# A change to a kernel

A Trainium2 kernel in Tile. Each change is traced through the code before it is run; then its result is given, and at the end why.

## The inputs

From the reference program:

~~~python
D_MODEL = 1024
BATCH = 1
SEQ = 512
DEPTH = 2
N_A_LAYERS = DEPTH // 2
N_B_LAYERS = DEPTH - N_A_LAYERS
EXPAND = 2
D_A = EXPAND * D_MODEL
POOL_WINDOWS = (2, 4, 8, 16)
N_POOL_GROUPS = len(POOL_WINDOWS)
POOL_GW = D_A // N_POOL_GROUPS
ATTN_PAIRS = ((128, 1), (512, 4), (2048, 16))
N_GROUPS = len(ATTN_PAIRS)
N_HEADS = 16
HEAD_DIM = D_MODEL // N_HEADS
D_B = N_HEADS * HEAD_DIM
BLK = 128
DN_ALPHA = (2 * DEPTH) ** 0.25
DN_BETA = (8 * DEPTH) ** -0.25
LN_EPS = 1e-5
NEG_INF = -1e30
DEPTH_2 = 1
MIX_W = 1024
CONV_K = 3
CONV_GROUPS = 8
HEAD_DIM_2 = 64
N_KV = 4
HPG = N_HEADS // N_KV
KV_W = N_KV * HEAD_DIM_2
L_CMP = 32
STRIDE_CMP = 16
CMP_HIDDEN = 128
L_SEL = 64
N_SEL_BLOCKS = 16
WINDOW = 512
Q_BLOCK = 16
CHUNK = 128
GM_GROUPS = 8
GM_GW = MIX_W // GM_GROUPS
N_BRANCH = 3
EPS = 1e-6
NEG = -1e30
A_OFF = 0
A_COLS = 4 * MIX_W
B_OFF = A_OFF + A_COLS
B_COLS = 2 * MIX_W + 6 * KV_W + 3 * N_HEADS
C_OFF = B_OFF + B_COLS
C_COLS = 3 * MIX_W
G_OFF = C_OFF + C_COLS
def setup_inputs(seed=0):
    out = dict(first_inputs(seed))
    for name, value in second_inputs(seed + 1).items():
        if name != "x":
            out[name + "_2"] = value
    for name, value in third_inputs(seed + 2).items():
        if name != "x":
            out[name + "_3"] = value
    return out
def setup_inputs(seed=0):
    import zlib
    import numpy as np
    out = dict(_drawn_inputs(seed))
    spreads = {}
    factors = {'norm2_w_3': 3.184}
    for name, (base, spread) in spreads.items():
        noise = np.random.default_rng([zlib.crc32(name.encode()), seed]).standard_normal(out[name].shape)
        drawn = base * np.exp(spread * noise) if base else spread * noise
        out[name] = __import__('jax').numpy.asarray(drawn.astype(out[name].dtype))
    for name, factor in factors.items():
        out[name] = (out[name] * factor).astype(out[name].dtype)
    return out
~~~

## The kernel

This version passes the check below. Parts that the changes do not touch are left out, as marked.

~~~python
import math
from contextlib import ExitStack
import numpy as np
import concourse.bass as bass
import concourse.tile as tile
from concourse import mybir
F32 = mybir.dt.float32
F32R = mybir.dt.float32r
I32 = mybir.dt.int32
U8 = mybir.dt.uint8
AF = mybir.ActivationFunctionType
ALU = mybir.AluOpType
AX = mybir.AxisListType
PSUM = bass.MemoryType.PSUM
P = 128
S = 512
D = 1024
NT = S // P
KT = D // P
ALPHA = 4.0 ** 0.25
LN_EPS = 1e-5
EPS = 1e-6
NEG = -1e30
POOL_W = (2, 4, 8, 16)
SLOPES_1 = [[2.0 ** (-8.0 * (g * 16 + h + 1) / 48) for h in range(16)] for g in range(3)]
SLOPES_2 = [2.0 ** (-8.0 * (h + 1) / 16) for h in range(16)]
LOG_G_MIN = -math.log(1e-6)
NF = 22
CHUNKS = ((0, 4), (4, 4), (8, 4), (12, 4), (16, 4), (20, 2))
CTX_J = 5
CTX_AT = {"a": 4, "b": 1, "l": 1, "m": 2, "r": 5, "s": 1}
CTX_LATE = 5
GLA_AHEAD = 200
HALVES = (slice(0, 64), slice(64, P)), (slice(64, P), slice(0, 64))
FIRST = 1000000
NCUT = 5
NQ = 4
SLATE = 5
SL2 = 4
CMOD = 2, 3, 3
CPOOL = 1
CUT = slice(0, S // 2), slice(S // 2, S)
ATT_AHEAD = 120
VECS, NVEC = {}, 0
# ... lines 45 to 47 left out
class K:
    def __init__(self, ctx, tc, I):
        self.tc, self.nc, self.I = tc, tc.nc, I
        self.tasks, self.cols = [], {}
        self.wlo = self.nc.vector
        ep = ctx.enter_context
        self.const = ep(tc.tile_pool(name="const", bufs=1))
        self.wp = ep(tc.tile_pool(name="wp", bufs=3))
        self.big = ep(tc.tile_pool(name="big", bufs=6))
        self.wk = ep(tc.tile_pool(name="wk", bufs=2))
        self.sm = ep(tc.tile_pool(name="sm", bufs=3))
        self.mmp = ep(tc.tile_pool(name="mmp", bufs=3, space=PSUM))
        self.sp = ep(tc.tile_pool(name="sp", bufs=2, space=PSUM))
        self.tp = ep(tc.tile_pool(name="tp", bufs=2, space=PSUM))
        self.op = ep(tc.tile_pool(name="op", bufs=1, space=PSUM))
        self.dr = ep(tc.tile_pool(name="dr", bufs=1, space=bass.MemoryType.DRAM))
    def b16(self, dt=F32, shape=(P, KT, S), name="b"):
        return self.big.tile(list(shape), dt, name=name, tag="b16")
    def f(self, name, shape=(P, S), dt=F32):
        return self.wk.tile(list(shape), dt, name=name, tag="f", bufs=8)
    def qt(self, name, shape=(P, 2, S), dt=F32):
        return self.wk.tile(list(shape), dt, name=name, tag="q", bufs=2)
    def a(self, name, shape=(P, S), dt=F32):
        return self.wk.tile(list(shape), dt, name=name, tag="a", bufs=6)
    def x4(self, name, shape=(P, D), dt=F32):
        return self.wk.tile(list(shape), dt, name=name, tag="x4", bufs=6)
    def small(self, shape, tag="sm", dt=F32, bufs=None):
        return self.sm.tile(list(shape), dt, name=tag, tag=tag, bufs=bufs)
    def mm(self, shape=(P, S), name="mm"):
        return self.mmp.tile(list(shape), F32, name=name, tag="mm")
    def ps_s(self, shape=(P, S)):
        return self.sp.tile(list(shape), F32, name="S", tag="S")
    def ps_t(self, shape=(P, NT, P)):
        return self.tp.tile(list(shape), F32, name="T", tag="T")
    def ps_o(self, shape=(P, S)):
        return self.op.tile(list(shape), F32, name="O", tag="O")
    def col(self, name, shape):
        t = self.const.tile(list(shape), F32, name=name)
        self.nc.sync.dma_start(out=t, in_=self.I[name])
        return t
    def colb(self, name, shape):
        t = self.wk.tile(list(shape), F32, name=name, tag="B", bufs=3)
        self.nc.sync.dma_start(out=t, in_=self.I[name])
        return t
    def row(self, ap, n=D):
        t = self.x4("row", (P, n))
        self.nc.sync.dma_start(out=t, in_=bass.AP(tensor=ap.tensor, offset=ap.offset, ap=[[0, P], [1, n]]))
        return t
    def wraw(self, src, kt, n):
        r = self.wp.tile([P, kt, n], F32, name="wr", tag="wr", bufs=3)
        self.nc.sync.dma_start(out=r, in_=src)
        return r
    def w(self, src, kt, n=P, offset=None):
        with self.tc.high_priority(offset=offset):
            r = self.wraw(src, kt, n)
            h = self.wp.tile([P, kt, n], F32R, name="wh", tag="wh")
            l = self.wp.tile([P, kt, n], F32R, name="wl", tag="wl")
            self.nc.scalar.activation(h, r, AF.Copy)
            self.wlo.tensor_sub(l, r, h.bitcast(F32))
        return h, l
    def split(self, hi, lo, src):
        self.nc.scalar.activation(hi, src, AF.Copy)
        self.nc.vector.tensor_sub(lo, src, hi.bitcast(F32))
    def prod_a(self, ps, w, x, kt, first=True, last=True, tok=slice(0, S), k0=0):
        mm = self.nc.tensor.matmul
        (wh, wl), (xh, xl) = w, x
        for k in range(kt):
            mm(ps, lhsT=wh[:, k], rhs=xh[:, k0 + k, tok], start=first and k == 0, stop=False)
            mm(ps, lhsT=wh[:, k], rhs=xl[:, k0 + k, tok], start=False, stop=False)
            mm(ps, lhsT=wl[:, k], rhs=xh[:, k0 + k, tok], start=False, stop=last and k == kt - 1)
    def form_a(self, src, x, kt=KT, tok=slice(0, S), n=P, w=None):
        w = w or self.w(src, kt, n)
        ps = self.mm((n, tok.stop - tok.start))
        self.prod_a(ps, w, x, kt, tok=tok)
        return ps
    def forms_cut(self, srcs, x):
        ws = [self.w(s, KT) for s in srcs]
        ps = [self.mm() for _ in srcs]
        for tok in CUT:
            for w, p in zip(ws, ps):
                self.prod_a(p[:, tok], w, x, KT, tok=tok)
        return ps
    def prod_b(self, ps, ws, x, sel, kts, k0=0, first=True, last=True):
        mm = self.nc.tensor.matmul
        xh, xl = x
# ... lines 133 to 142 left out
    def w_b(self, src, k0, kts):
        out, k = [], k0
        for n in kts:
            out.append(self.w(src[:, k:k + n, :], n, 256))
            k += n
        return out
    def form_b(self, src, x, evac, sels, kts=(4, 4), k0w=0, k0x=0, pair=True):
        ws = self.w_b(src, k0w, kts)
        n = len(sels)
        i = 0
        while i < n:
            c = 2 if pair and i + 1 < n else 1
            ps = self.mm((P, c, 256))
            for j in range(c):
                self.prod_b(ps[:, j], ws, x, sels[i + j], kts, k0=k0x)
            evac(i, c, ps)
            i += c
    def silu2(self, out, x):
        self.nc.scalar.activation(out, x, AF.Tanh, scale=0.5)
        self.nc.vector.scalar_tensor_tensor(out, out, 1.0, x, op0=ALU.add, op1=ALU.mult)
    def table_after(self, ins, name="natural_log_exp_and_others"):
        with self.tc.issue_after(ins.ins):
            return self.nc.scalar.preload_act_table_set(name)
    def rsqrt(self, v, n, mult, eps, eng=None):
        e = eng or self.nc.vector
        def fma(out, a, b, y):
            if eng is None:
                e.scalar_tensor_tensor(out, a, b, y, op0=ALU.add, op1=ALU.mult)
            else:
                u = self.small((P, n), "rs_u", bufs=2)
                e.tensor_scalar(u, a, b, 0.0, op0=ALU.add, op1=ALU.add)
                e.tensor_mul(out, u, y)
        x, y, a, t, xc = (self.small((P, n), "rs_" + c, bufs=2) for c in "xyatc")
        self.nc.vector.tensor_scalar(x, v, mult, eps, op0=ALU.mult, op1=ALU.add)
        e.tensor_scalar(y.bitcast(I32), x.bitcast(I32), -0.5, float(0x5F3759DF), op0=ALU.mult, op1=ALU.add)
        e.tensor_mul(a, y, y)
        e.tensor_scalar(xc, x, -0.5 * 0.375 ** 3, 0.0, op0=ALU.mult, op1=ALU.add)
        e.tensor_mul(a, a, x)
        fma(t, a, -10.0 / 3, a)
        fma(y, t, 5.0, y)
        e.tensor_mul(a, y, y)
        e.tensor_mul(a, a, xc)
        fma(y, a, 1.5 * 0.375, y)
        return y
    def mean_rstd(self, halves, eps):
        nc = self.nc
        st = self.small((P, len(halves), 6), "bn")
        for i, h in enumerate(halves):
            nc.vector.bn_stats(st[:, i], h)
        mv = self.small((P, 2), "mv")
        nc.vector.bn_aggr(mv, st)
        return mv[:, 0:1], self.rsqrt(mv[:, 1:2], 1, 1.0, eps)
    def bcast_tok(self, src, n=NT):
        t = self.ps_s((P, n, P))
        for i in range(n):
            self.nc.tensor.transpose(t[:, i], src[:, i:i + 1].to_broadcast([P, P]), self.ident)
        return t.rearrange("p a b -> p (a b)")
    def ln_stats(self, st, j, y):
        t = self.ps_t()
        for n in range(NT):
            self.nc.tensor.transpose(t[:, n], y[:, n * P:(n + 1) * P], self.ident)
        for n in range(NT):
            self.nc.vector.bn_stats(st[:, n, j], t[:, n])
    def ln_end(self, st, eps, eng=None):
        mv = self.small((P, NT, 2), "mv4", bufs=1)
        for n in range(NT):
            self.nc.vector.bn_aggr(mv[:, n], st[:, n])
        m = self.bcast_tok(mv[:, :, 0])
        return m, self.bcast_tok(self.rsqrt(mv[:, :, 1], NT, 1.0, eps, eng))
    def rms_add(self, ps, j, x):
        sq = self.f("sq")
        self.nc.scalar.activation(sq, x, AF.Square)
        self.nc.tensor.matmul(ps, lhsT=self.ones.to_broadcast([P, P]), rhs=sq, start=j == 0, stop=j == KT - 1)
    def rms_diag(self, ps, t):
        for n in range(NT):
            d = self.f("dg", (P, P))
            self.nc.vector.tensor_tensor_reduce(out=d, in0=ps[:, n * P:(n + 1) * P], in1=self.ident, scale=1.0, scalar=0.0,
                                                op0=ALU.mult, op1=ALU.add, accum_out=t[:, n:n + 1])
        return t
    def rms_acc(self, acc, j, x):
        if j == 0:
            self.nc.scalar.activation(acc, x, AF.Square)
        else:
            sq = self.f("sq", (P, x.shape[-1]))
            self.nc.scalar.activation(sq, x, AF.Square)
            self.nc.vector.tensor_add(acc, acc, sq)
    def rms_sum(self, acc, ps=None):
        if ps is None:
            ps = self.mm((P, acc.shape[-1] // P))
        for i in range(ps.shape[-1]):
            self.nc.tensor.matmul(ps[:, i:i + 1], lhsT=acc[:, i * P:(i + 1) * P], rhs=self.ones, start=True, stop=True)
        return ps
    def rms_end(self, ps):
        n = ps.shape[-1]
        return self.bcast_tok(self.rsqrt(ps, n, 1.0 / D, EPS), n)
    def modulate(self, j, x, r, A, B, dst, tok=slice(0, S)):
        t = self.f("md", (P, tok.stop - tok.start))
        self.nc.vector.scalar_tensor_tensor(t, x[:, tok], A[:, j:j + 1], r, op0=ALU.mult, op1=ALU.mult)
        self.split_add(dst, j, t, B[:, j:j + 1], tok)
    def split_add(self, dst, j, t, b, tok=slice(0, S)):
        hi = dst[0][:, j, tok]
        self.nc.scalar.activation(hi, t, AF.Identity, bias=b)
        self.nc.vector.scalar_tensor_tensor(dst[1][:, j, tok], t, b, hi.bitcast(F32), op0=ALU.add, op1=ALU.subtract)
# ... lines 246 to 248 left out
        self.wlo = self.nc.gpsimd
# ... lines 250 to 261 left out
    def steps(self, ctx, at):
        for _ in range(CTX_AT[at]):
            next(ctx)
    def vec_input(self, i):
        def load():
            src = self.I["crow"][i]
            self.nc.sync.dma_start(out=self.crow, in_=bass.AP(tensor=src.tensor, offset=src.offset, ap=[[0, P], [1, D]]))
            self.nc.scalar.activation(self.crow, self.crow, AF.Silu)
        self.tasks.append(load)
    def add_vec(self, name, w, b, i, g=None, one=False):
        nc = self.nc
        o = self.cols[name] = self.const.tile([P, KT], F32, name="vec_" + name)
        st = []
        def piece(j):
            if j == 0:
                st.append(self.small((P, KT, NQ), "vq", bufs=1))
            r = self.x4("gr")
            nc.sync.dma_start(out=r, in_=self.I[w][8 * i + j])
            for q in range(NQ):
                sl = slice(q * D // NQ, (q + 1) * D // NQ)
                nc.vector.tensor_tensor_reduce(out=r[:, sl], in0=r[:, sl], in1=self.crow[:, sl], scale=1.0, scalar=0.0,
                                               op0=ALU.mult, op1=ALU.add, accum_out=st[0][:, j, q:q + 1])
        def done():
            nc.vector.tensor_reduce(o, st[0], axis=AX.X, op=ALU.add)
            nc.vector.tensor_add(o, o, self.vec(b, i))
            if one:
                nc.vector.scalar_tensor_tensor(o, o, 1.0, self.vec(*g), op0=ALU.add, op1=ALU.mult)
            elif g:
                nc.vector.tensor_mul(o, o, self.vec(*g))
        self.tasks += [lambda j=j: piece(j) for j in range(8)] + [done]
    def bg(self, n):
        for _ in range(n):
            if self.tasks:
                self.tasks.pop(0)()
    def vec(self, name, i=0):
        o = VECS[name] + i
        return self.vecs[:, 8 * o:8 * o + 8]
    def setup(self):
        nc, c = self.nc, self.const
        self.crow = self.wk.tile([P, D], F32, name="crow", tag="c4", bufs=1)
        self.ident = self.col("ident", (P, P))
        self.ones = c.tile([P, 1], F32, name="ones")
        nc.vector.memset(self.ones, 1.0)
        self.vecs = self.col("vecs", (P, 8 * NVEC))
def load_x(k):
    nc = k.nc
    acc = k.b16(name="xT")
    xh, xl = k.b16(F32R, name="xh"), k.b16(F32R, name="xl")
    x = (xh, xl)
    with k.tc.high_priority(offset=FIRST):
        for j in range(8):
            nc.sync.dma_start(out=acc[:, j], in_=k.I["xT"][:, j])
            k.split(xh[:, j], xl[:, j], acc[:, j])
    return acc, x
def block1(k, ctx, w0, acc, x):
# ... lines 317 to 319 left out
    PADW = 16
# ... lines 321 to 376 left out
def ln_apply(k, l, j, a, mean, rstd, dst=None):
    nc = k.nc
    b = k.vec("ln_b", l)[:, j:j + 1]
    nc.vector.tensor_sub(a, a, mean)
    nc.vector.scalar_tensor_tensor(a, a, k.vec("ln_g", l)[:, j:j + 1], rstd, op0=ALU.mult, op1=ALU.mult)
    if dst:
        k.split_add(dst, j, a, b)
    nc.scalar.activation(a, a, AF.Identity, bias=b)
# ... lines 385 to 426 left out
def block1b(k, ctx, acc, h1, x2d):
    nc, I = k.nc, k.I
    R = k.wk.tile([P, 4, P], F32, name="R", tag="cR", bufs=1)
# ... lines 430 to 433 left out
    V = [None] * 3
    for j in range(8):
# ... lines 436 to 442 left out
        k.wlo = nc.vector
# ... lines 444 to 450 left out
        KH, KL = k.x4("KH", (P, 2, S), F32R), k.f("KL", dt=F32R)
# ... lines 452 to 466 left out
        for g in range(2):
            po = k.ps_o((P, 2, NT, 64))
            ml.append(k.small((P, NT, 4), f"ml{g}"))
            with k.tc.high_priority(offset=(ATT_AHEAD, 0)[g]):
                for hh in range(2):
# ... lines 472 to 474 left out
                    B = k.wk.tile([P, 2, P], F32, name="B", tag="B", bufs=3)
                    for i in range(2):
                        nc.gpsimd.tensor_scalar(B[:, i], R[:, 2 * g + i], SLOPES_1[g + (i if g else 0)][h], 0.0, op0=ALU.mult, op1=ALU.add)
                    B = B.rearrange("p a b -> p (a b)")
# ... lines 479 to 537 left out
    ss = k.mm()
# ... lines 539 to 542 left out
    k.xx = k.rms_diag(ss, k.const.tile([P, NT], F32, name="xx"))
    r = k.rms_end(k.xx)
    h = k.b16(F32R, name="h2h"), k.b16(F32R, name="h2l")
    k.wlo = nc.gpsimd
# ... lines 547 to 550 left out
def branch(k, i, y, hT, mT, js=range(8)):
    nc, I = k.nc, k.I
    for j in js:
        th = k.f("th")
        end = nc.scalar.activation(th, k.form_a(I["w_g2"][8 * i + j], hT), AF.Tanh, scale=0.5)
        ps = k.form_a(I["w_br"][i, j], y)
        if i == 0:
            nc.vector.scalar_tensor_tensor(mT[:, j], th, 1.0, ps, op0=ALU.add, op1=ALU.mult)
        else:
            nc.vector.scalar_tensor_tensor(th, th, 1.0, ps, op0=ALU.add, op1=ALU.mult)
            nc.gpsimd.tensor_add(mT[:, j], mT[:, j], th)
    return end
# ... lines 563 to 590 left out
def block2(k, ctx, hT, x2d, x3d):
    nc, I = k.nc, k.I
    nat = [lambda t, kk, n=n: t[:, kk, n * P:(n + 1) * P] for n in range(NT)]
    RS = k.wk.tile([P, S], F32, name="RS", tag="cR", bufs=1)
    nc.sync.dma_start(out=RS, in_=I["RS"])
    c4 = k.wk.tile([P, 4, P], F32, name="c4", tag="c4", bufs=1)
    RC = c4[:, 0].rearrange("p (n i) -> p n i", n=NT)
# ... lines 598 to 620 left out
    def compress(nm, kg):
# ... lines 622 to 630 left out
        hs = k.wk.tile([P, 4, 32], F32, name="hs", tag="B", bufs=3)
        nc.vector.memset(hs, 0.0)
        nc.scalar.activation(hs[:, :, :31], ph[:, :124].rearrange("p (h j) -> p h j", h=4), AF.Silu, bias=pb)
        if nm == "k":
            w2 = k.wk.tile([P, P], F32, name="w2", tag="B", bufs=3)
# ... lines 636 to 642 left out
        else:
            w2 = k.wk.tile([P, 64], F32, name="w2", tag="B", bufs=3)
# ... lines 645 to 650 left out
    VV = []
    def values(b):
        t = k.x4("vs", (P, NT, 256))
        k.form_b(I["w_vs"][b], hT, lambda i, c, ps: nc.vector.tensor_copy(t[:, i:i + c], ps), nat)
        VV.append(t)
    k.wlo = nc.gpsimd
    kg = blocks("k"), blocks("v")
    k.wlo = nc.vector
# ... lines 659 to 668 left out
    gN = k.wk.tile([P, NT, 16, 3], F32, name="gN", tag="B", bufs=3)
# ... lines 670 to 672 left out
    ON = k.b16(shape=(P, NT, 16, 64), name="ON")
# ... lines 674 to 676 left out
    for kp in range(2):
        KK = []
# ... lines 679 to 688 left out
        for i in range(4):
# ... lines 690 to 722 left out
            for par in range(2):
                h = 8 * kp + 4 * par + i
                vs = slice(128 * kp + 64 * par, 128 * kp + 64 * par + 64)
                B = k.f("B")
# ... lines 727 to 729 left out
                for n in range(NT):
                    W = (n + 1) * P
# ... lines 732 to 779 left out
    def evac(i, c, ps, cc):
        nc.scalar.activation(vN[:, i:i + c, cc * 256:(cc + 1) * 256], ps, AF.Gelu_apprx_tanh)
        if cc == 3:
            for n in range(i, i + c):
                a = vN[:, n]
                mean, rstd = k.mean_rstd([a[:, :512], a[:, 512:]], EPS)
                nc.vector.tensor_scalar(a, a, mean, rstd, op0=ALU.subtract, op1=ALU.mult)
                nc.vector.tensor_mul(a, a, lg)
                nc.vector.tensor_add(a, a, lb)
# ... lines 789 to 791 left out
    for j in range(8):
# ... lines 793 to 800 left out
        nc.vector.tensor_add(c.rearrange("p (n i) -> p n i", n=NT), sps, bs[:, None, j * P:(j + 1) * P].to_broadcast([P, NT, P]))
        nc.gpsimd.tensor_mul(u, u, z)
        nc.vector.scalar_tensor_tensor(c, c, 0.5, u, op0=ALU.mult, op1=ALU.mult)
        k.split(y[0][:, j], y[1][:, j], c)
# ... lines 805 to 817 left out
    for j in range(8):
# ... lines 819 to 822 left out
        k.rms_acc(uu, j, a)
        t = k.f("xu") if j else xu
        nc.vector.tensor_mul(t, a, res[:, j])
        if j:
            nc.vector.tensor_add(xu, xu, t)
    k.wlo = nc.gpsimd
    k.steps(ctx, "s")
    t = k.mm((P, 3, NT))
    for i, s in enumerate((oo, uu, xu)):
        k.rms_sum(s, t[:, i])
    r = k.rsqrt(t[:, 0], NT, 1.0 / D, EPS)
    v = k.small((P, NT), "rs_v")
    nc.vector.tensor_mul(v, t[:, 1], r)
# ... lines 836 to 869 left out
def ctx_steps(k):
    nc, I = k.nc, k.I
    CT = 256
    k.ctxd = k.dr.tile([P, 8, 2, P], F32, name="ctxd")
    A, B = k.cols["Ac"], k.cols["Bc"]
    hc = k.b16(F32R, shape=(P, 2, KT, CT), name="hc")
    x = (hc[:, 0], hc[:, 1])
    keep = k.dr.tile([P, KT, CT], F32, name="hcd")
    ss = k.f("ss", (P, CT))
    for q in range(4):
        t = k.f("ctx", (P, 2, CT))
        nc.sync.dma_start(out=t, in_=I["ctx"][:, 2 * q:2 * q + 2])
        for j in range(2):
            k.rms_acc(ss, 2 * q + j, t[:, j])
    r = k.rms_end(k.rms_sum(ss))
    for q in range(4):
        t = k.f("ctx", (P, 2, CT))
        nc.sync.dma_start(out=t, in_=I["ctx"][:, 2 * q:2 * q + 2])
        nc.vector.tensor_mul(t, t, r[:, None, :].to_broadcast([P, 2, CT]))
        for j in range(2):
            c = 2 * q + j
# ... lines 891 to 893 left out
    yield
    sels = [lambda t, kk, n=n: t[:, kk, n * P:(n + 1) * P] for n in range(2)]
    for h in range(8):
        if h == CTX_LATE:
# ... lines 898 to 904 left out
        if h % 2 == 0:
            vc = k.qt("vc", (P, 2, 256))
            k.form_b(I["w_i3"][h // 2], x, lambda i, c, ps: nc.scalar.activation(vc[:, i:i + c], ps, AF.Copy), sels)
            yield
        pf = k.form_a(I["w_f3"][h], x, tok=slice(0, CT))
        pb = k.form_a(I["w_f3"][8 + h], x, tok=slice(0, CT))
        w = k.x4("cx", (P, 4, CT))
        kk, nl = w[:, :2], w[:, 2:]
        decay(k, [((pf, pb), kk, nl)])
        yield
        one = k.ones.to_broadcast([P, CT])
        for d in range(2):
            nc.vector.tensor_tensor_scan(nl[:, d], one, nl[:, d], 0.0, op0=ALU.mult, op1=ALU.add)
# ... lines 918 to 930 left out
        for d in range(2):
            for c in range(2):
                nc.tensor.matmul(po[:, d], lhsT=kn[:, 2 * d + c], rhs=vc[:, c, (h % 2) * P:(h % 2 + 1) * P], start=c == 0, stop=c == 1)
        st = kk[:, 0].rearrange("p (d i) -> p d i", i=P)
        nc.scalar.activation(st, po, AF.Copy)
        nc.sync.dma_start(out=k.ctxd[:, h], in_=st)
        if h == CTX_LATE - 1:
            hc = x = None
        yield
LEVELS = (128, 64, 32, 16, 8)
DIAG = 4
BEFORE = "c0 v0 g0 c1 v1 g1 c2 v2 g2 c3 v3 g3"
BESIDE = ("c4 h0 g4", "h1 g5", "h2", "c5 h3 g6", "h4 g7", "h5", "c6 h6", "h7 c7")
def gla_gates(k, h, hT):
    out = []
    for i in range(2):
        tile = (k.x4, k.qt)[i]
        ps2 = [k.form_a(k.I["w_f3"][8 * d + h + i], hT) for d in range(2)]
        out.append((ps2, tile("kk", (P, 2, S)), tile("sp", (P, 2, S))))
    decay(k, out)
    return [x[1:] for x in out]
def gla_front(k, h, hT, R, rst, q, t, nl):
# ... lines 953 to 959 left out
    tot = k.small((P, 2, NT), "tot")
    c4 = lambda t: t.rearrange("p (c i) -> p c i", i=P)
    nc.vector.tensor_scalar(tot[:, 0], c4(R[:, 1])[:, :, P - 1], -1.0, None, op0=ALU.mult)
    nc.vector.scalar_tensor_tensor(tot[:, 1], c4(R[:, 3])[:, :, P - 1], -1.0, c4(nl[:, 1])[:, :, P - 1], op0=ALU.mult, op1=ALU.subtract)
    return tot
def gla_back(k, h, hT, V, R, q, tot, masks, gnw, DB, y):
    nc, I = k.nc, k.I
    pp = R[:, 1::2]
    q2 = q[:, None, :].to_broadcast([P, 2, S])
    blk = lambda c, b, n=32: slice(c * P + n * b, c * P + n * b + n)
    sub = lambda b, n=32: slice(n * b, n * b + n)
    psA, psD = k.ps_s((P, NT, P)), k.ps_s((P, 4, NT, 32))
    QD, KD = k.x4("QD", (P, 2, S)), k.x4("KD", (P, 2, S))
    b8 = lambda t: t.rearrange("p (b l) -> p b l", l=DIAG)
    for d in range(2):
        pm = b8(pp[:, d])[:, :, DIAG // 2:DIAG // 2 + 1].to_broadcast([P, S // DIAG, DIAG])
        for T, r in ((QD, pp[:, d]), (KD, R[:, 2 * d])):
            a, b = (b8(r), pm) if d == 0 else (pm, b8(r))
            nc.vector.tensor_sub(b8(T[:, d]), a, b)
    nc.scalar.activation(QD, QD, AF.Exp, scale=-1.0)
    nc.scalar.activation(KD, KD, AF.Exp)
    nc.vector.tensor_mul(QD, QD, q2)
    for d in range(2):
        for c in range(NT):
            for b in range(4):
                nc.tensor.matmul(psD[sub(b), 2 + d, c], lhsT=KD[:, d, blk(c, b)], rhs=QD[:, d, blk(c, b)], start=True, stop=True)
    for L in LEVELS:
        hl, nb = L // 2, S // L
        E = k.x4("E", (P, 2, S))
        rv, ev = (t.rearrange("p d (b l) -> p d b l", l=L) for t in (R, E))
        mid = lambda a: a[:, :, :, hl:hl + 1].to_broadcast([P, 2, nb, hl])
        nc.vector.tensor_sub(ev[:, :, :, :hl], mid(rv[:, 1::2]), rv[:, 0::3, :, :hl])
        nc.vector.tensor_sub(ev[:, :, :, hl:], rv[:, 2:0:-1, :, hl:], mid(rv[:, 3::-2]))
        nc.scalar.activation(E, E, AF.Exp, scale=-1.0)
        nc.vector.tensor_mul(E[:, 1], E[:, 1], q)
        n = max(hl, 32)
        for c in range(NT):
            for b in range(P // n):
                o = b ^ 1 if L >= 64 else b
                out = psA[sub(b, n), c, sub(o, n)] if L >= 32 else psD[sub(b), L == 8, c]
                nc.tensor.matmul(out, lhsT=E[:, 0, blk(c, b, n)], rhs=E[:, 1, blk(c, o, n)], start=True, stop=True)
    A = k.f("A", (P, NT, P))
    nc.scalar.activation(A, psA, AF.Copy)
    cp = nc.vector.copy_predicated
    m = lambda i, r=slice(0, P): masks[r, i:i + 1, :].to_broadcast([r.stop - r.start, NT, 32])
    for d in range(2):
        cp(DB[:, d], m(2 + d), psD[:, 2 + d])
    D = k.wk.tile([P, NT, 32], F32, name="D", tag="B", bufs=3)
    nc.vector.tensor_add(D, DB[:, 0], DB[:, 1])
    for i in range(2):
        cp(D, m(i), psD[:, i])
    for b in range(4):
        cp(A[sub(b), :, sub(b)], m(4, sub(b)), D[sub(b)])
    dec = k.small((P, 2, NT), "dec")
    nc.scalar.activation(dec, tot, AF.Exp)
    QI, KI = (k.a("QI"), k.a("QI")), (k.a("KI"), k.a("KI"))
    nc.scalar.activation(QI[0], pp[:, 0], AF.Exp, scale=-1.0)
    for c in range(NT):
        cs = slice(c * P, (c + 1) * P)
        nc.scalar.activation(QI[1][:, cs], pp[:, 1, cs], AF.Exp, bias=tot[:, 1, c:c + 1])
        if c < NT - 1:
            nc.scalar.activation(KI[0][:, cs], R[:, 0, cs], AF.Exp, bias=tot[:, 0, c:c + 1])
# ... lines 1022 to 1024 left out
    SS = k.x4("SS", (P, 2, NT, P))
    hv = slice(h * P, (h + 1) * P)
    nc.sync.dma_start(out=SS[:, 0, 0], in_=k.ctxd[:, h, 0])
    nc.sync.dma_start(out=SS[:, 1, NT - 1], in_=k.ctxd[:, h, 1])
    for d in range(2):
        tps = k.ps_t()
        cs = (0, 1, 2) if d == 0 else (3, 2, 1)
        for c in cs:
            nc.tensor.transpose(tps[:, c], KI[d][:, c * P:(c + 1) * P], k.ident)
        kn = k.f("kn", (P, NT, P))
        nc.scalar.activation(kn[:, min(cs):max(cs) + 1], tps[:, min(cs):max(cs) + 1], AF.Copy)
        ps = k.ps_s((P, NT, P))
        for c in cs:
            nc.tensor.matmul(ps[:, c], lhsT=kn[:, c], rhs=V[:, c, hv], start=True, stop=True)
        for c in cs:
            o = c + 1 if d == 0 else c - 1
            nc.vector.scalar_tensor_tensor(SS[:, d, o], SS[:, d, c], dec[:, d, c:c + 1], ps[:, c], op0=ALU.mult, op1=ALU.add)
    po = k.ps_o((P, NT, P))
    for c in range(NT):
        cs = slice(c * P, (c + 1) * P)
        nc.tensor.matmul(po[:, c], lhsT=A[:, c], rhs=V[:, c, hv], start=True, stop=False)
        nc.tensor.matmul(po[:, c], lhsT=QI[0][:, cs], rhs=SS[:, 0, c], start=False, stop=False)
        nc.tensor.matmul(po[:, c], lhsT=QI[1][:, cs], rhs=SS[:, 1, c], start=False, stop=True)
    ss = k.small((P, NT), "ss4")
    o = k.f("o3", (P, NT, P))
    for c in range(NT):
        nc.scalar.activation(o[:, c], po[:, c], AF.Square, accum_out=ss[:, c:c + 1])
    r = k.rsqrt(ss, NT, 1.0 / P, EPS)
    nc.vector.tensor_mul(o, po, r[:, :, None].to_broadcast([P, NT, P]))
    sg = k.f("sg3")
    k.silu2(sg, k.form_a(I["w_gg3"][h], hT))
    tps = k.ps_t()
    for c in range(NT):
        nc.tensor.transpose(tps[:, c], o[:, c], k.ident)
    nc.vector.scalar_tensor_tensor(sg, tps.rearrange("p a b -> p (a b)"), gnw, sg, op0=ALU.mult, op1=ALU.mult)
    k.split(y[0][:, h], y[1][:, h], sg)
def block3(k, hT, x3d, out):
    nc, I = k.nc, k.I
    nat = [lambda t, kk, n=n: t[:, kk, n * P:(n + 1) * P] for n in range(NT)]
    rst = k.wk.tile([P, S], F32, name="rst", tag="cR", bufs=1)
    nc.sync.dma_start(out=rst, in_=I["rst"])
    masks = k.const.tile([P, 5, 32], U8, name="masks")
    mf = k.f("mf", (P, 5, 32))
    nc.sync.dma_start(out=mf, in_=I["masks"])
    nc.vector.tensor_copy(masks, mf)
    gnw = k.col("gnw", (P, 1))
    nc.vector.tensor_scalar(gnw, gnw, 0.5, None, op0=ALU.mult)
    dww, dwb = k.colb("dww", (P, 8, 31)), k.col("dwb", (P, 8))
    clw, clb = k.col("clw", (P, 8)), k.col("clb", (P, 8))
    nc.vector.tensor_scalar(dww, dww, 0.5, None, op0=ALU.mult)
    V = k.b16(shape=(P, NT, D), name="V3")
    cyd, gcd, ghd = (k.dr.tile([P, KT, S], F32, name=n) for n in ("cyd", "gcd", "ghd"))
    bst = k.small((P, NT, 8, 6), "bst", bufs=1)
    late, wait = [], [SLATE]
    def conv(j):
        th = k.a("th")
        nc.scalar.activation(th, k.form_a(I["w_cvb"][j], hT), AF.Tanh, scale=0.5)
        u = k.f("uc", (P, S + 30))
        nc.gpsimd.memset(u[:, :15], 0.0)
        nc.gpsimd.memset(u[:, S + 15:], 0.0)
        nc.vector.scalar_tensor_tensor(u[:, 15:S + 15], th, 1.0, k.form_a(I["w_cva"][j], hT), op0=ALU.add, op1=ALU.mult)
        c = k.a("cy")
        nc.vector.tensor_scalar(c, u[:, :S], dww[:, j, 0:1], dwb[:, j:j + 1], op0=ALU.mult, op1=ALU.add)
        npt = 5 if j >= 4 else 0
        if npt:
            d = k.a("cd")
            for i, t in enumerate(range(31 - npt, 31)):
                e = k.f("ce") if i else d
                nc.gpsimd.tensor_scalar(e, u[:, t:t + S], dww[:, j, t:t + 1], 0.0, op0=ALU.mult, op1=ALU.add)
                if i:
                    nc.gpsimd.tensor_add(d, d, e)
        for t in range(1, 31 - npt):
            nc.vector.scalar_tensor_tensor(c, u[:, t:t + S], dww[:, j, t:t + 1], c, op0=ALU.mult, op1=ALU.add)
        if npt:
            nc.vector.tensor_add(c, c, d)
        late.append([wait[0], lambda: k.ln_stats(bst, j, c)])
        nc.sync.dma_start(out=cyd[:, j], in_=c)
    def gate(src, j, dst):
        th = k.f("th")
        nc.scalar.activation(th, k.form_a(src[j], hT), AF.Tanh, scale=0.5)
        nc.sync.dma_start(out=dst[:, j], in_=th)
    def value(cc):
        k.form_b(I["w_i3"][cc], hT, lambda i, c, ps: nc.scalar.activation(V[:, i:i + c, cc * 256:(cc + 1) * 256], ps, AF.Copy), nat)
    def run(items):
        for it in items.split():
            n = int(it[1])
            for t in late:
                t[0] -= 1
            while late and late[0][0] < 0:
                late.pop(0)[1]()
            {"c": lambda: conv(n), "v": lambda: value(n), "g": lambda: gate(I["w_gcv"], n, gcd), "h": lambda: gate(I["w_ghg"], n, ghd)}[it[0]]()
    k.wlo = nc.gpsimd
    run(BEFORE[:5])
    k.wlo = nc.vector
    run(BEFORE[5:])
    wait[0] = SL2
    DB = k.wk.tile([P, 2, NT, 32], F32, name="DB", tag="B", bufs=3)
    nc.gpsimd.memset(DB, 0.0)
    R = k.b16(shape=(P, 2, 4, S), name="R3")
    y = k.b16(F32R, name="yhgh"), k.b16(F32R, name="yhgl")
    k.wlo = nc.gpsimd
    q = k.wk.tile([P, 2, S], F32, name="q3", tag="c4", bufs=1)
    gates, tot = gla_gates(k, 0, hT), []
    for j in range(-1, 8):
        if j < 7:
            if j % 2 and j > 0:
                gates += gla_gates(k, j + 1, hT)
            i = (j + 1) % 2
            tot.append(gla_front(k, j + 1, hT, R[:, i], rst, q[:, i], *gates[j + 1]))
        if j < 0:
            continue
        with k.tc.high_priority(offset=GLA_AHEAD):
            gla_back(k, j, hT, V, R[:, j % 2], q[:, j % 2], tot[j], masks, gnw, DB, y)
        run(BESIDE[j])
    for t in late:
        t[1]()
    k.wlo = nc.vector
    yT = k.b16(name="yT")
    mean, rstd = k.ln_end(bst, EPS)
    yc = k.b16(F32R, name="ycvh"), k.b16(F32R, name="ycvl")
    for j in range(8):
# ... lines 1146 to 1154 left out
    for j in range(8):
        th = k.f("th")
        nc.sync.dma_start(out=th, in_=gcd[:, j])
        nc.vector.scalar_tensor_tensor(th, th, 1.0, k.form_a(I["w_cv_out"][j], yc), op0=ALU.add, op1=ALU.mult)
        nc.gpsimd.tensor_add(yT[:, j], yT[:, j], th)
    mo = k.b16(F32R, name="y3h"), k.b16(F32R, name="y3l")
    for j in range(8):
# ... lines 1162 to 1164 left out
    for q in range(4):
        nc.sync.dma_start(out=res[:, 2 * q:2 * q + 2], in_=x3d[:, 2 * q:2 * q + 2])
    ss = k.a("ss")
    g = k.cols["gt1"]
    h2 = k.b16(F32R, name="h4h"), k.b16(F32R, name="h4l")
    def add(j, tok=slice(0, S), w=None):
        ps = k.form_a(I["w_out3"][j], mo, tok=tok, w=w)
        a = res[:, j, tok]
        nc.vector.scalar_tensor_tensor(a, ps, g[:, j:j + 1], a, op0=ALU.mult, op1=ALU.add)
        k.rms_acc(ss[:, tok], j, a)
    k.halves(I["w_out3"], add, lambda c: (k.rms_end(k.rms_sum(ss[:, CUT[c]])),),
             lambda j, tok, r: k.modulate(j, res[:, j], r, k.cols["A4"], k.cols["B4"], h2, tok), NCUT, CMOD)
    fw, fb = k.colb("fdw", (P, NF, 9)), k.col("fdb", (P, NF))
    g, fin = k.cols["gt2"], k.vec("final_w")
    acc = k.b16(name="acc3")
    ss = k.a("ss")
    def down(c0, nk, ft, j):
        ps = k.form_a(I["w_down"][j, :, c0:c0 + nk], (ft[:, 0], ft[:, 1]), kt=nk)
        a = acc[:, j]
        nc.vector.scalar_tensor_tensor(a, ps, g[:, j:j + 1], a if c0 else res[:, j], op0=ALU.mult, op1=ALU.add)
        if c0 + nk == NF:
            k.rms_acc(ss, j, a)
    todo = []
    for c0, nk in CHUNKS:
        ft = k.b16(F32R, shape=(P, 2, 4, S), name="ft")
        for jj in range(nk):
            j = c0 + jj
            u = k.x4("up", (P, 10, 66))
            nc.gpsimd.memset(u, 0.0)
            pu, pg = k.forms_cut((I["w_up"][j], I["w_up"][NF + j]), h2) if j == 0 else (k.form_a(I["w_up"][j], h2), None)
            nc.scalar.activation(u[:, 1:9, 1:65], pu.rearrange("p (a b) -> p a b", a=8), AF.Copy)
            c = k.f("fc", (P, 8, 64))
# ... lines 1197 to 1204 left out
            if j == CPOOL:
                k.wlo = nc.vector
            for _ in range((0, 2, 3, 3)[jj] if nk == 4 else (2, 6)[jj]):
                if todo:
                    down(*todo.pop(0))
        todo = [(c0, nk, ft, j) for j in range(8)]
    for t in todo:
        down(*t)
    r = k.rms_end(k.rms_sum(ss))
    for j in range(8):
        a = acc[:, j]
        nc.vector.scalar_tensor_tensor(a, a, fin[:, j:j + 1], r, op0=ALU.mult, op1=ALU.mult)
        nc.sync.dma_start(out=out[:, j], in_=a)
def body(tc, I, out):
    with ExitStack() as es:
# ... lines 1220 to 1223 left out
        x2d = k.dr.tile([P, KT, S], F32, name="x2d")
        x3d = k.dr.tile([P, KT, S], F32, name="x3d")
        k.vec_input(0)
        k.add_vec("Bc", "w_mod", "b_mod", 0)
        k.add_vec("Ac", "w_mod", "b_mod", 1, ("norm1_w",), True)
        k.vec_input(1)
        k.add_vec("B2", "w_ada", "b_ada", 0)
        k.add_vec("A2", "w_ada", "b_ada", 1, ("g_pre",), True)
        k.add_vec("G2", "w_ada", "b_ada", 2, ("g_post",))
        k.vec_input(2)
        k.add_vec("B3", "w_mod", "b_mod", 0)
        k.add_vec("A3", "w_mod", "b_mod", 1, ("norm1_w",), True)
        k.add_vec("gt1", "w_mod", "b_mod", 2)
        k.add_vec("B4", "w_mod", "b_mod", 3)
        k.add_vec("A4", "w_mod", "b_mod", 4, ("norm2_w",), True)
        k.add_vec("gt2", "w_mod", "b_mod", 5)
        ctx = ctx_steps(k)
# ... lines 1241 to 1244 left out
def pack_a(w):
    k, n = w.shape
    return w.reshape(k // P, P, n // P, P).transpose(2, 1, 0, 3)
def pack_b(w):
    k, n = w.shape
    return w.reshape(k // P, P, n // 256, 256).transpose(2, 1, 0, 3)
def pack_t(w):
    return w.T.reshape(-1, P, w.shape[0])
def cols(v):
    return v.reshape(-1, P).T
def constants():
    f = np.float32
    p = np.arange(P)[:, None]
    out = {"ident": np.eye(P, dtype=f), "invcnt": np.repeat((1.0 / np.arange(1, 17, dtype=f))[None], P, 0)}
    c = np.arange(256)[None]
    rel = P + p - c
    r0 = np.where((rel >= 0) & (rel <= 128), -rel, NEG)
    c = np.arange(P)[None]
    rel = p - c
    r1 = np.where(rel >= 0, -4 * rel, NEG)
    r2 = np.where((rel >= 0) & (rel % 4 == 0), -4 * rel, NEG)
    c = np.arange(S)[None]
    rel = p + 384 - c
    out["RS"] = np.where(rel >= 0, -rel, NEG).astype(f)
    tq = np.arange(NT)[None, :, None] * P + p[:, :, None]
    j = np.arange(32)[None, None]
    rel = tq - (16 * j + 31)
    out["RC"] = np.where((rel >= 0) & (j < 31), -rel, NEG).astype(f)
    si, ti = np.arange(P)[:, None] % 32, np.arange(32)[None]
    same = lambda n: si // n == ti // n
    out["masks"] = np.stack([same(16) & ~same(8), same(8) & ~same(4), same(4) & (si <= ti), same(4) & (si >= ti), same(16)], 1).astype(f)
    out["rst"] = np.repeat((np.arange(S) % P != 0).astype(f)[None], P, 0)
    out["cvalid"] = (p >= 31).astype(f)
    out["R"] = np.stack([r0[:, :P], r0[:, P:], r1, r2], 1).astype(f)
    return out
def pack(i):
    a = {k: np.asarray(v) for k, v in i.items()}
    o = constants()
    x = a["x"][0]
    o["xT"] = x.T.reshape(KT, P, S).transpose(1, 0, 2)
    o["w_in_a"] = pack_a(a["w_in_a"][0])
    o["w_grp_a"] = np.stack([pack_a(a["w_grp_a"][0, g]) for g in range(4)])
    o["scale_a"] = cols(a["scale_a"][0])
    o["w_out_a"] = pack_a(a["w_out_a"][0])
# ... lines 1289 to 1295 left out
    vs.update(final_w=a["final_norm_w_3"])
    o["crow"] = np.stack([a[n].reshape(D) for n in ("c_ctx_3", "c_2", "c_3")])
    o["vecs"] = np.concatenate([cols(vs[n]) for n in VECS], 1)
    w = a["w_in_2"][0]
    o["w_a2"] = pack_a(w[:, :4096])
    b = w[:, 4096:4096 + 3632]
    q = b[:, :1024].reshape(D, 2, 2, 4, 64).transpose(0, 1, 3, 2, 4).reshape(D, 1024)
    o["w_q2"] = pack_a(q)
    for i, n in enumerate(("w_ck", "w_cv")):
        o[n] = pack_a(b[:, 1024 + 256 * i:1280 + 256 * i])
    o["w_ks"] = pack_a(np.concatenate([b[:, 1536:1792], b[:, 2048:2304]], 1))
    o["w_vs"] = pack_b(np.concatenate([b[:, 1792:2048], b[:, 2304:2560]], 1))
    o["w_z2"] = pack_a(b[:, 2560:3584])
    o["w_gl"] = b[:, 3584:].reshape(KT, P, 48).transpose(1, 0, 2)
# ... lines 1310 to 1312 left out
    for n in ("k", "v"):
        o["pos_c" + n] = a[f"pos_c{n}_2"][0].reshape(16, P).T
        o[f"w_c{n}1"] = a[f"w_c{n}1_2"][0].reshape(16, P, P).transpose(1, 0, 2)
    o["w_ck2"] = np.concatenate([a["w_ck2_2"][0]] * 2, 1)
    o["w_cv2"] = a["w_cv2_2"][0]
    o["conv_w"] = a["conv_w_2"][0].reshape(3, 8, P).transpose(2, 1, 0)
# ... lines 1319 to 1321 left out
    o["b_s"] = a["b_s_2"][0].reshape(1, 1024)
    o["w_br"] = np.stack([pack_a(a["w_br_2"][0, i]) for i in range(3)])
    o["w_out2"] = pack_a(a["w_out_2"][0])
    o["ctx"] = a["ctx_3"][0].T.reshape(KT, P, 256).transpose(1, 0, 2)
    o["w_mod"] = pack_t(a["w_mod_3"][0])
    w = a["w_in_3"][0]
    part = lambda i: w[:, i * 1024:(i + 1) * 1024]
    o["w_q3"] = pack_a(part(0))
    o["w_f3"] = pack_a(w[:, 1024:3072])
# ... lines 1331 to 1335 left out
    o["w_out3"] = pack_a(a["w_out_3"][0])
    o["dww"] = a["cv_dw_w_3"][0].reshape(31, 8, P).transpose(2, 1, 0)
    o["dwb"], o["clw"], o["clb"] = (cols(a[n][0]) for n in ("cv_dw_b_3", "cv_ln_w_3", "cv_ln_b_3"))
    o["w_up"], o["w_down"] = pack_a(a["w_up_3"][0]), pack_a(a["w_down_3"][0])
    o["fdw"] = a["ffn_dw_w_3"][0].reshape(9, NF, P).transpose(2, 1, 0)
    o["fdb"] = cols(a["ffn_dw_b_3"][0])
    return {k: np.ascontiguousarray(v) for k, v in o.items()}
def kernel(**inputs):
    import concourse.bacc as bacc
    from concourse.bass_utils import run_bass_kernel_spmd
    arrays = {"in_" + n: v for n, v in pack(inputs).items()}
    nc = bacc.Bacc("TRN2", target_bir_lowering=False, num_devices=1)
    I = {n[3:]: nc.dram_tensor(n, v.shape, mybir.dt.from_np(v.dtype), kind="ExternalInput").ap() for n, v in arrays.items()}
    out = nc.dram_tensor("out_0", (P, KT, S), F32, kind="ExternalOutput").ap()
    with tile.TileContext(nc) as tc:
        body(tc, I, out)
    r = run_bass_kernel_spmd(nc, [arrays], core_ids=[0])
    return r.results[0]["out_0"].transpose(1, 0, 2).reshape(D, S).T.reshape(1, S, D)
~~~

## The check

Each version is built for the chip and then run in the instruction-level simulator with its race detector on. The run must end, and the outputs must be finite and agree with the reference within bounds. A version can fail by a data race, a semaphore race, a deadlock, NaN or inf, wrong values, a read of memory that it has not written, or a refusal by the build. The simulator fills memory that was never written with NaN and refuses most reads of bytes that still belong to an earlier tile. Tile gives a tile its slot at its first write; tiles of one tag take their slots in the order in which the code first writes them, while other ready work may be reordered; a deadlock over slots is found when the kernel is built.

## Change 1, to the kernel above

~~~diff
--- before.py
+++ after.py
@@ -937,8 +937,8 @@
         if h == CTX_LATE - 1:
             hc = x = None
         yield
-LEVELS = (128, 64, 32, 16, 8)
-DIAG = 4
+LEVELS = (128, 64, 32, 16)
+DIAG = 8
 BEFORE = "c0 v0 g0 c1 v1 g1 c2 v2 g2 c3 v3 g3"
 BESIDE = ("c4 h0 g4", "h1 g5", "h2", "c5 h3 g6", "h4 g7", "h5", "c6 h6", "h7 c7")
 def gla_gates(k, h, hT):
@@ -968,7 +968,7 @@
     q2 = q[:, None, :].to_broadcast([P, 2, S])
     blk = lambda c, b, n=32: slice(c * P + n * b, c * P + n * b + n)
     sub = lambda b, n=32: slice(n * b, n * b + n)
-    psA, psD = k.ps_s((P, NT, P)), k.ps_s((P, 4, NT, 32))
+    psA, psD = k.ps_s((P, NT, P)), k.ps_s((P, 3, NT, 32))
     QD, KD = k.x4("QD", (P, 2, S)), k.x4("KD", (P, 2, S))
     b8 = lambda t: t.rearrange("p (b l) -> p b l", l=DIAG)
     for d in range(2):
@@ -982,7 +982,7 @@
     for d in range(2):
         for c in range(NT):
             for b in range(4):
-                nc.tensor.matmul(psD[sub(b), 2 + d, c], lhsT=KD[:, d, blk(c, b)], rhs=QD[:, d, blk(c, b)], start=True, stop=True)
+                nc.tensor.matmul(psD[sub(b), 1 + d, c], lhsT=KD[:, d, blk(c, b)], rhs=QD[:, d, blk(c, b)], start=True, stop=True)
     for L in LEVELS:
         hl, nb = L // 2, S // L
         E = k.x4("E", (P, 2, S))
@@ -996,20 +996,18 @@
         for c in range(NT):
             for b in range(P // n):
                 o = b ^ 1 if L >= 64 else b
-                out = psA[sub(b, n), c, sub(o, n)] if L >= 32 else psD[sub(b), L == 8, c]
+                out = psA[sub(b, n), c, sub(o, n)] if L >= 32 else psD[sub(b), 0, c]
                 nc.tensor.matmul(out, lhsT=E[:, 0, blk(c, b, n)], rhs=E[:, 1, blk(c, o, n)], start=True, stop=True)
     A = k.f("A", (P, NT, P))
     nc.scalar.activation(A, psA, AF.Copy)
     cp = nc.vector.copy_predicated
-    m = lambda i, r=slice(0, P): masks[r, i:i + 1, :].to_broadcast([r.stop - r.start, NT, 32])
+    m = lambda i: masks[:, i:i + 1, :].to_broadcast([P, NT, 32])
     for d in range(2):
-        cp(DB[:, d], m(2 + d), psD[:, 2 + d])
+        cp(DB[:, d], m(1 + d), psD[:, 1 + d])
     D = k.wk.tile([P, NT, 32], F32, name="D", tag="B", bufs=3)
     nc.vector.tensor_add(D, DB[:, 0], DB[:, 1])
-    for i in range(2):
-        cp(D, m(i), psD[:, i])
-    for b in range(4):
-        cp(A[sub(b), :, sub(b)], m(4, sub(b)), D[sub(b)])
+    cp(D, m(0), psD[:, 0])
+    cp(A.rearrange("p c (b i) -> p c b i", b=4), masks[:, None, 3:].to_broadcast([P, NT, 4, 32]), D[:, :, None].to_broadcast([P, NT, 4, 32]))
     dec = k.small((P, 2, NT), "dec")
     nc.scalar.activation(dec, tot, AF.Exp)
     QI, KI = (k.a("QI"), k.a("QI")), (k.a("KI"), k.a("KI"))
@@ -1049,7 +1047,7 @@
     o = k.f("o3", (P, NT, P))
     for c in range(NT):
         nc.scalar.activation(o[:, c], po[:, c], AF.Square, accum_out=ss[:, c:c + 1])
-    r = k.rsqrt(ss, NT, 1.0 / P, EPS)
+    r = k.rsqrt(ss, NT, 1.0 / P, EPS, nc.gpsimd)
     nc.vector.tensor_mul(o, po, r[:, :, None].to_broadcast([P, NT, P]))
     sg = k.f("sg3")
     k.silu2(sg, k.form_a(I["w_gg3"][h], hT))
@@ -1063,8 +1061,8 @@
     nat = [lambda t, kk, n=n: t[:, kk, n * P:(n + 1) * P] for n in range(NT)]
     rst = k.wk.tile([P, S], F32, name="rst", tag="cR", bufs=1)
     nc.sync.dma_start(out=rst, in_=I["rst"])
-    masks = k.const.tile([P, 5, 32], U8, name="masks")
-    mf = k.f("mf", (P, 5, 32))
+    masks = k.const.tile([P, 7, 32], U8, name="masks")
+    mf = k.f("mf", (P, 7, 32))
     nc.sync.dma_start(out=mf, in_=I["masks"])
     nc.vector.tensor_copy(masks, mf)
     gnw = k.col("gnw", (P, 1))
@@ -1085,18 +1083,8 @@
         nc.vector.scalar_tensor_tensor(u[:, 15:S + 15], th, 1.0, k.form_a(I["w_cva"][j], hT), op0=ALU.add, op1=ALU.mult)
         c = k.a("cy")
         nc.vector.tensor_scalar(c, u[:, :S], dww[:, j, 0:1], dwb[:, j:j + 1], op0=ALU.mult, op1=ALU.add)
-        npt = 5 if j >= 4 else 0
-        if npt:
-            d = k.a("cd")
-            for i, t in enumerate(range(31 - npt, 31)):
-                e = k.f("ce") if i else d
-                nc.gpsimd.tensor_scalar(e, u[:, t:t + S], dww[:, j, t:t + 1], 0.0, op0=ALU.mult, op1=ALU.add)
-                if i:
-                    nc.gpsimd.tensor_add(d, d, e)
-        for t in range(1, 31 - npt):
+        for t in range(1, 31):
             nc.vector.scalar_tensor_tensor(c, u[:, t:t + S], dww[:, j, t:t + 1], c, op0=ALU.mult, op1=ALU.add)
-        if npt:
-            nc.vector.tensor_add(c, c, d)
         late.append([wait[0], lambda: k.ln_stats(bst, j, c)])
         nc.sync.dma_start(out=cyd[:, j], in_=c)
     def gate(src, j, dst):
@@ -1272,7 +1260,8 @@
     out["RC"] = np.where((rel >= 0) & (j < 31), -rel, NEG).astype(f)
     si, ti = np.arange(P)[:, None] % 32, np.arange(32)[None]
     same = lambda n: si // n == ti // n
-    out["masks"] = np.stack([same(16) & ~same(8), same(8) & ~same(4), same(4) & (si <= ti), same(4) & (si >= ti), same(16)], 1).astype(f)
+    own = [same(16) & (p // 32 == b) for b in range(4)]
+    out["masks"] = np.stack([same(16) & ~same(8), same(8) & (si <= ti), same(8) & (si >= ti), *own], 1).astype(f)
     out["rst"] = np.repeat((np.arange(S) % P != 0).astype(f)[None], P, 0)
     out["cvalid"] = (p >= 31).astype(f)
     out["R"] = np.stack([r0[:, :P], r0[:, P:], r1, r2], 1).astype(f)
~~~

### Trace

**Step 1. The hunks in order.**
- `LEVELS` loses 8; `DIAG` goes from 4 to 8. This touches the views `b8`, the pivot index and the E loop.
- `psD` shrinks to `(P, 3, NT, 32)`, PSUM tag S.
- The diagonal matmuls write plane `1 + d`.
- The level loop sends L = 16 to plane 0.
- `m` loses its row argument, DB copies use mask and plane `1 + d`, D takes one masked copy, and A takes one copy with three free dims instead of four quadrant copies.
- The o3 rsqrt gets `nc.gpsimd`, so small tag `rs_u` is used.
- `masks` and `mf` have 7 planes.
- `conv` drops the GpSimd taps (`cd` of tag a, `ce` of tag f).
- `constants()` builds 7 masks.

**Step 2. Mask planes.** `np.stack([same(16) & ~same(8), same(8) & (si <= ti), same(8) & (si >= ti), *own], 1)` stacks 3 + 4 arrays of (128, 32), giving (128, 7, 32). `own` broadcasts (128, 32) against `p // 32 == b` of (128, 1). `p` is still the column set at the top; only `c` and `rel` are rebound in between. The DRAM shape comes from the packed array and equals `mf`'s (P, 7, 32): 896 bytes in a 2176-byte f slot. The U8 tile grows from 160 to 224 bytes. `tensor_copy(masks, mf)` writes all 7 planes before use.

**Step 3. Are all plane indices renumbered together?** Plane 0 receives L = 16 (`psD[sub(b), 0, c]`) and is read with `m(0)`, same 16 but not same 8. Planes 1 and 2 receive d = 0 and 1 and are read with `m(1 + d)`: `si <= ti` for d = 0, `si >= ti` for d = 1. Rows are keys (`lhsT=KD`) and columns are queries, so forward takes key ≤ query. The numbering agrees.

**Step 4. Does the level split still cover every pair once?** L = 128: n = 64, o = b^1, so off-diagonal 64-blocks. L = 64: n = 32, o = b^1. L = 32: n = 32, o = b, the 32-diagonal, correct outside same(16). L = 16: hl = 8, pairs in one 16-block but in different 8-blocks. Pairs within 8 are left to QD and KD. The old level 8 covered pairs within 8 but not within 4, and the widened triangles of `same(8)` now take them. Each direction lies in its own triangle, and the position s = t is in both as before. The cover is complete.

**Step 5. psD bytes and banks.** 3·4·32·4 = 1536 bytes, inside one 2 KiB bank. For each c in 0..3 and b in 0..3, quadrant b of planes 1, 2 and 0 is written, so all 128 partitions × 3 planes × 4 × 32 are filled before the copies read. Every matmul has start=True and stop=True and nothing accumulates, so clearing the written-bits of the quadrant loses no sum; the PSUM page says only bits are cleared, not data. No unwritten element is read.

**Step 6. Pivot views.** `b8` gives 64 blocks of 8; `pm` takes index 4 and broadcasts to [P, 64, 8], matching `S // DIAG` = 64. All four `tensor_sub` calls have equal shapes.

**Step 7. Can the longer block overflow the exponentials?** The pivot is now at most 4 positions away. The lines of `decay` and most of `gla_front` are left out. `LOG_G_MIN = -math.log(1e-6)` is 13.8; if it bounds each step, a factor is at most about e^55 ≈ 1e24, finite in fp32. The product of two factors could reach e^110, past fp32's e^88, only where key and query lie on the wrong side or in different 8-blocks. Those places are dropped by the predicates: DB copies only inside `same(8)` with the right triangle, and for kept pairs QD times KD is the true decay, at most about one times the operands. An inf in PSUM would also need nearly every step in a block at the floor, which ordinary gate values do not approach. Accuracy: kept terms carry the same difference-of-sums rounding as before. This is a small residual risk, not a finding.

**Step 8. DB and D.** DB is zeroed once by `nc.gpsimd.memset(DB, 0.0)`; each head overwrites exactly the same triangle, so elements outside stay 0. D = DB0 + DB1, then plane 0 fills the rest of each 16-block. Inside same(16) every element is from the present head.

**Step 9. The single copy into A.** `A.rearrange("p c (b i) -> p c b i", b=4)` is [128, 4, 4, 32]. The mask `masks[:, None, 3:]` is [128, 1, 4, 32] broadcast over c. D is [128, 4, 1, 32] broadcast over b. For p = 40 (b = 1, si = 8), only plane 4 can be set, for ti in 0..15: A[40, c, 32..47] takes D[40, c, 0..15]. For p = 127, plane 6 with ti 16..31 replaces columns 112..127. This equals the four old copies. Operands have three free dims; `tensor_sub(ev[:, :, :, :hl], ...)` has the same count, and the DVE scalar-operand page describes the three-pattern layout as 3-D. All operands are in SBUF and start at partition 0, so the quadrant rule for two SBUF inputs is met. D does not overlap A. A is fully written by `activation(A, psA, AF.Copy)` first, and its transposed use as lhsT follows.

**Step 10. rsqrt on GpSimd.** Could it touch PSUM? `ss` comes from `accum_out` into the small pool, and `x` is still made by `nc.vector.tensor_scalar`. The GpSimd operations read only x, y, a, xc, u, t, all in SBUF. Values: `fma` computes (a + b + 0)·y, equal to the fused form. The integer seed multiplies by -0.5 and adds 0x5F3759DF; the GPSIMD page says ordinary elementwise arithmetic is in fp32, whose rounding at 1.6e9 is about 64 units, negligible before two refinements. u is written before it is read in each call; two buffers serve two calls. `t` is read by the second fma and `y` is updated in place elementwise. `nc.vector.tensor_mul(o, po, r...)` waits on the last GpSimd write through Tile's dependency tracking. The Pool instructions of this `rsqrt` all work on tiles that start at partition 0 and span all 128 partitions, so they involve the same cores.

**Step 11. Conv taps.** For j = 4..7, `range(1, 31)` plus the initial tap 0 is 31 taps; formerly 26 on Vector and 5 on GpSimd. The last read is u[:, 30:542], and u has S + 30 = 542 columns. Both pads are memset. Nothing else reads `d` or `e`. The sum differs only in rounding.

**Step 12. Slots.** Could fewer tiles alter a deadlock? Tag a: c4 is held across h0, g4, h1, g5 and popped before h2, c2 is popped only before c4 and c3 only before h1, so two are held beside a `gla_back`, while one `gla_back` needs four; 2 + 4 ≤ 6, and c6 with c7 holds two after the last heads. Tag f loses e, tag x4 loses one E per head, and S is unchanged at two. `rs_u` adds at most two 16-byte tiles before padding. Pressure otherwise falls.

**Step 13. Weighing.** No fault found. The riskiest new access is the broadcast copy into A; `own = [same(16) & (p // 32 == b) for b in range(4)]` together with the equal shapes in the call closes it. Remaining doubts are the builder's acceptance of its three-free-dim mask and unseen gate extremes under `DIAG = 8`. The forecast is that the version passes.

Verdict before the run: it passes the check (chance of passing: 87 in 100).

### Result

The version produced NaN or inf.

~~~text
NonfiniteError: S_19187 has 1 nonfinite elements, 0.006103515625%
~~~

## Trying a fix

Step 7 names this overflow but dismisses it. In `S_19187`, 1 of 16384 elements (0.0061%) fits one `psD` plane, 128 × 4 × 32, checked before its predicate drops anything. `DIAG = 8` lets dropped pairs span seven steps, e^97. Scaling the product preserves kept pairs; clamping would not.

~~~diff
--- before.py
+++ after.py
@@ -979,5 +979,5 @@
     nc.scalar.activation(QD, QD, AF.Exp, scale=-1.0)
     nc.scalar.activation(KD, KD, AF.Exp)
-    nc.vector.tensor_mul(QD, QD, q2)
+    nc.vector.scalar_tensor_tensor(QD, QD, 2.0 ** -32, q2, op0=ALU.mult, op1=ALU.mult)
     for d in range(2):
         for c in range(NT):
@@ -1007,4 +1007,5 @@
     D = k.wk.tile([P, NT, 32], F32, name="D", tag="B", bufs=3)
     nc.vector.tensor_add(D, DB[:, 0], DB[:, 1])
+    nc.vector.tensor_scalar(D, D, 2.0 ** 32, None, op0=ALU.mult)
     cp(D, m(0), psD[:, 0])
     cp(A.rearrange("p c (b i) -> p c b i", b=4), masks[:, None, 3:].to_broadcast([P, NT, 4, 32]), D[:, :, None].to_broadcast([P, NT, 4, 32]))
~~~

Seven floor steps give about e^97; 2^-32 takes off e^22, leaving e^75 and room for `q` and the sum over 128 channels. D is scaled back exactly before the unscaled plane 0 enters. The smallest kept query factor is about e^-77 times `q`, still normal unless `q` is tiny. No tile is added. A hidden second fault remains possible in the broadcast copy into A or in the left-out gate lines. Chance of passing: 84 in 100.

The patched version passed the check.

The run bears out the overflow; the patched version was not run on a chip. The patch cures it: `2.0 ** -32` makes the products themselves smaller, and `2.0 ** 32` restores D. The try's "seven steps, e^97" rests on `LOG_G_MIN` bounding a step in `decay`, whose body is left out. The price is one Vector instruction more per head and the smallest kept products, which may underflow. By the same arithmetic, scaling KD instead of QD should serve too; that was not run.

## Why change 1 failed

A matmul computes every pair of its 32 by 32 block, and the check lists "NaN or inf" among the failures, so each product, and the sum of 128 of them, must fit fp32, below about e^88.7, before a mask acts. Before the change `DIAG = 4` with level 8 kept three steps, 3 × 13.8 = 41, about 1e18, if `LOG_G_MIN` bounds a step. Kept pairs have true decays, so on a chip the inf would probably sit only in elements that the predicates drop.

The trace in hindsight. Step 7 went wrong. It found the overflow, then closed it: "Those places are dropped by the predicates", and an inf "would also need nearly every step in a block at the floor, which ordinary gate values do not approach." Dropping acts only after the matmul has written psD. The gate values were assumed, not derived; no printed line limits them below the floor.

Its number was also loose: e^110 counts four steps on each side, but pivot index 4 of 8 gives four and three. Compared with 41 for `DIAG = 4`, the printed constants showed the safety margin vanish. Step 13 reduced this to "unseen gate extremes" and ranked the broadcast copy into A as the greater risk, which the patched version keeps and passes. The GpSimd rsqrt and the pure Vector taps stay in it unchanged too.

To carry over. When a pivoted exponential block grows, bound the product of both factors at the masked-out pairs too, with the largest step times (block length minus one) against fp32's 88.7, leaving room for the operands and the sum; a predicate after the matmul does not keep inf out of PSUM.
